# A change to a kernel

A Trainium2 kernel in raw Bass for eight cores. Each change is traced through the code before it is run; then its result is given, and at the end why.

## The inputs

From the reference program:

~~~python
D_MODEL = 1024
BATCH = 16
SEQ = 2048
DEPTH = 1
CHUNK = 64
CONV_CH = D_MODEL
CONV_WIDTH = 31
RET_HEADS = 4
RET_DK = D_MODEL // RET_HEADS
RET_DV = 2 * RET_DK
RET_QK = RET_HEADS * RET_DK
RET_V = RET_HEADS * RET_DV
FFN_HIDDEN = 2816
FFN_CONV_WIDTH = 3
PLE_DIM = 256
ROPE_BASE = 10000.0
LN_EPS = 1e-5
DEEPNORM_ALPHA = (2.0 * DEPTH) ** 0.25
DEEPNORM_BETA = (8.0 * DEPTH) ** -0.25
SPLIT_IDX = (
    CONV_CH,
    2 * CONV_CH,
    2 * CONV_CH + RET_QK,
    2 * CONV_CH + 2 * RET_QK,
    2 * CONV_CH + 2 * RET_QK + RET_V,
    2 * CONV_CH + 2 * RET_QK + 2 * RET_V,
    2 * CONV_CH + 2 * RET_QK + 2 * RET_V + D_MODEL,
)
IN_COLS = 2 * CONV_CH + 2 * RET_QK + 2 * RET_V + 2 * D_MODEL
def setup_inputs(seed: int = 0) -> dict:
    key = jax.random.key(seed)
    ks = jax.random.split(key, 32)
    f32 = jnp.float32
    L = DEPTH
    x = jax.random.normal(ks[0], (BATCH, SEQ, D_MODEL), f32)
    offsets = jax.random.randint(ks[1], (BATCH, 1), 0, 64) * CHUNK
    positions = (offsets + jnp.arange(SEQ, dtype=jnp.int32)[None, :]).astype(jnp.int32)
    p = jax.random.normal(ks[2], (DEPTH, BATCH, SEQ, PLE_DIM), f32)
    beta = DEEPNORM_BETA
    def gain(k, shape):
        return 1.0 + 0.05 * jax.random.normal(k, shape, f32)
    def small(k, shape):
        return 0.02 * jax.random.normal(k, shape, f32)
    return {
        'x': x,
        'positions': positions,
        'p': p,
        'ln0_g': gain(ks[3], (D_MODEL,)),
        'ln0_b': small(ks[4], (D_MODEL,)),
        'w_in': jax.random.normal(ks[5], (L, D_MODEL, IN_COLS), f32) * D_MODEL ** -0.5,
        'b_gate': small(ks[6], (L, 2, D_MODEL)),
        'conv_dw_w': jax.random.normal(ks[7], (L, CONV_WIDTH, CONV_CH), f32) * CONV_WIDTH ** -0.5,
        'conv_dw_b': small(ks[8], (L, CONV_CH)),
        'conv_ln_g': gain(ks[9], (L, CONV_CH)),
        'conv_ln_b': small(ks[10], (L, CONV_CH)),
        'w_conv_o': _xavier(ks[11], (L, CONV_CH, D_MODEL), beta),
        'b_conv_o': small(ks[12], (L, D_MODEL)),
        'ret_gn_g': gain(ks[13], (L, RET_HEADS, RET_DV)),
        'w_ret_o': _xavier(ks[14], (L, RET_V, D_MODEL), beta),
        'w_out': _xavier(ks[15], (L, D_MODEL, D_MODEL), beta),
        'ln1_g': gain(ks[16], (L, D_MODEL)),
        'ln1_b': small(ks[17], (L, D_MODEL)),
        'w_ffn_up': _xavier(ks[18], (L, D_MODEL, 2 * FFN_HIDDEN), beta),
        'ffn_dw_w': jax.random.normal(ks[19], (L, FFN_CONV_WIDTH, 2 * FFN_HIDDEN), f32) * FFN_CONV_WIDTH ** -0.5,
        'ffn_dw_b': small(ks[20], (L, 2 * FFN_HIDDEN)),
        'w_ffn_down': _xavier(ks[21], (L, FFN_HIDDEN, D_MODEL), beta),
        'w_ple': _xavier(ks[22], (L, PLE_DIM, D_MODEL), beta),
        'w_ple_gate': jax.random.normal(ks[23], (L, D_MODEL, D_MODEL), f32) * D_MODEL ** -0.5,
        'b_ple_gate': small(ks[24], (L, D_MODEL)),
        'ln2_g': gain(ks[25], (L, D_MODEL)),
        'ln2_b': small(ks[26], (L, D_MODEL)),
    }
~~~

## The kernel

This version passes the check below. Parts that the changes do not touch are left out, as marked.

~~~python
import contextlib
import numpy as np
import concourse.bass as bass
import concourse.mybir as mybir
from concourse.bass_utils import run_bass_kernel_spmd
F32 = mybir.dt.float32
BF16 = mybir.dt.bfloat16
I32 = mybir.dt.int32
AF = mybir.ActivationFunctionType
ALU = mybir.AluOpType
NCORES = 8
D = 1024
# ... lines 13 to 38 left out
WALL = _wall()
WIDX = {k: i for i, k in enumerate(WALL)}
NW = len(WALL)
# ... lines 42 to 44 left out
def _pack_wall(w_in, w_co, w_ro, w_out, w_up, w_dn, w_ple, w_pg):
    out = np.zeros((NW, 128, 2048), np.float32)
    for i, key in enumerate(WALL):
# ... lines 48 to 84 left out
def _pcol(name, n):
    PCOLS[name] = (sum(v[1] for v in PCOLS.values()), n)
# ... lines 87 to 89 left out
NP = sum(v[1] for v in PCOLS.values())
# ... lines 91 to 168 left out
def build_nc(nblk=NBLK):
# ... lines 170 to 172 left out
    pos_d = nc.dram_tensor("pos", [1, TOK], I32, kind="ExternalInput").ap()
    p_d = nc.dram_tensor("p", [TOK, 256], F32, kind="ExternalInput").ap()
    par_d = nc.dram_tensor("params", [128, NP], F32, kind="ExternalInput").ap()
    mk_d = nc.dram_tensor("mask", [128, H * 256], F32, kind="ExternalInput").ap()
    id_d = nc.dram_tensor("ident", [128, 128], F32, kind="ExternalInput").ap()
    gb_d = nc.dram_tensor("rowvecs", [7, D], F32, kind="ExternalInput").ap()
    wf_d = nc.dram_tensor("weights", [NW, 128, 2048], F32, kind="ExternalInput").ap()
    wb_d = nc.dram_tensor("weights_bf", [NW, 128, 2048], BF16).ap()
    cw_d = nc.dram_tensor("convw_bf", [4, 128, 2048], BF16).ap()
    hs_d = nc.dram_tensor("h_kept", [TOK, D], F32).ap()
    out_d = nc.dram_tensor("out", [TOK, D], F32, kind="ExternalOutput").ap()
    ROWV = {"g0": 0, "b0": 1, "g1": 2, "b1": 3, "g2": 4, "b2": 5, "bpg": 6}
    with contextlib.ExitStack() as st:
        def sb(name, shape, dt):
            return st.enter_context(nc.sbuf_tensor(name, shape, dt))
        def ps(name, shape, dt):
            return st.enter_context(nc.psum_tensor(name, shape, dt))
        def sem(name):
            return st.enter_context(nc.semaphore(name))
        PAR = sb("PAR", [128, NP], F32)
        BGH = sb("BGH", [128, 16], F32)
        MK = sb("MK", [128, H, 256], F32)
        IDB = sb("IDB", [128, 128], BF16)
        ID4 = sb("ID4", [128, 32], BF16)
        ONB = sb("ONB", [128, 128], BF16)
        NEGH = sb("NEGH", [128, 2], F32)
        GV = sb("GV", [128, D], F32)
        BV = sb("BV", [128, D], F32)
        SF = sb("SF", [128, H, 2, 512], F32)
        WR = sb("WR", [128, NSLOT, 2048], BF16)
        BB = sb("BB", [128, 8, TB], BF16)
        XFS = sb("XFS", [128, 10240], BF16)
        UM = sb("UM", [128, 8 * 544], BF16)
        UH = sb("UH", [128, 8, 30], BF16)
        CS = sb("CS", [128, 2, TB], F32)
        RET = sb("RET", [128, 23296], BF16)
        Y32 = sb("Y32", [128, 8, TB], F32)
        FR = sb("FR", [128, 8, TB], F32)
        BA = sb("BA", [128, 8, TB], BF16)
        T = sb("T", [128, 4, D], F32)
        ST = sb("ST", [128, 2, TB], F32)
        PT = sb("PT", [128, 2, TB], BF16)
        POSI = sb("POSI", [128, TB], I32)
        SMALL = sb("SMALL", [128, 320], F32)
        ZHT = sb("ZHT", [128, 88], F32)
        CORR = sb("CORR", [128, 2, NJ, 2], F32)
        PS = [ps("PS%d" % i, [128, 512], F32) for i in range(8)]
        XB = XFS[:, 0:4096].rearrange("p (t c) -> p t c", t=4)
        FC = XFS[:, 4096:8192].bitcast(F32).rearrange("p (s t) -> p s t", s=4)
        SBF = XFS[:, 8192:10240].rearrange("p (s d e) -> p s d e", s=2, d=2)
        U = UM[:].rearrange("p (f t) -> p f t", f=8)
        MIX = UM[:, 0:4096].rearrange("p (f t) -> p f t", f=8)
        RTT = RET[:, 0:8192].rearrange("p (e t) -> p e t", e=16)
        QT = RET[:, 8192:10240].rearrange("p (s d t) -> p s d t", s=2, d=2)
        KT = RET[:, 10240:11264].rearrange("p (d t) -> p d t", d=2)
        KZ = RET[:, 11264:12288].rearrange("p (t d) -> p t d", t=4)
        VV = RET[:, 12288:14336].rearrange("p (t e) -> p t e", t=4)
        GG = RET[:, 14336:18432].bitcast(F32).rearrange("p (t e) -> p t e", t=4)
        RN = RET[:, 18432:20480].bitcast(F32).rearrange("p (s e) -> p s e", s=2)
        RB = RET[:, 20480:22528].rearrange("p (t e) -> p t e", t=4)
        SD = RET[:, 22528:23296].rearrange("p (c i) -> p c i", c=2)
        HID = RET[:, 0:NJ * TB].rearrange("p (j t) -> p j t", j=NJ)
        URA = RET[:, 11264:11264 + 8640].rearrange("p (s g t) -> p s g t", s=4, g=4)
        URB = XFS[:, 0:8640].rearrange("p (s g t) -> p s g t", s=4, g=4)
        UR = [URA, URB]
        A2 = FR[:].rearrange("p (s a) t -> p s a t", s=4)
        FRB = FR[:].rearrange("p a t -> p (a t)").bitcast(BF16)
        TH = T[:].rearrange("p t c -> p (t c)").bitcast(BF16)
        YBS = [FRB[:, 0:4096].rearrange("p (f t) -> p f t", f=8), TH[:, 0:4096].rearrange("p (f t) -> p f t", f=8)]
        SQS = [FRB[:, 4096:8192].rearrange("p (f t) -> p f t", f=8), TH[:, 4096:8192].rearrange("p (f t) -> p f t", f=8)]
        REGION = {
            "t0": T[:, 0:2, :].rearrange("p t c -> p (t c)"), "t1": T[:, 2:4, :].rearrange("p t c -> p (t c)"),
            "s": SF[:, 2:4, :, :].rearrange("p h d e -> p (h d e)"),
            "r0": RET[:, 0:4096].bitcast(F32), "r1": RET[:, 4096:8192].bitcast(F32),
            "ra": RET[:, 11264:15360].bitcast(F32), "rb": RET[:, 15360:19456].bitcast(F32),
            "f0": FR[:, 0:4, :].rearrange("p a t -> p (a t)"), "f1": FR[:, 4:8, :].rearrange("p a t -> p (a t)"),
            "y0": Y32[:, 0:4, :].rearrange("p a t -> p (a t)"), "y1": Y32[:, 4:8, :].rearrange("p a t -> p (a t)"),
            "u": UM[:, 0:4096].bitcast(F32), "x": XFS[:, 0:4096].bitcast(F32)}
        STAGE = ("s y0 y1 r0 r1 ra rb s y0 y1 r0 r1 s y0 f0 f1 r0 r1 s t0 t1 r1 y0 y1 f0 f1 s r1 y0 y1 f0 f1 "
                 "y0 y1 f0 f1 u f0 f1 u f0 f1 u f0 f1 u ra rb u ra rb ra rb ra rb ra "
# ... lines 253 to 260 stand in the diff
        ZH = ZHT[:, :].rearrange("p (c t) -> p c t", c=44)
        COS = CS[:, 0, :]
        SIN = CS[:, 1, :]
        def pc(name, f=None, n=1):
            o, w = PCOLS[name]
            if f is None:
                return PAR[:, o:o + w]
            return PAR[:, o + f:o + f + n]
        def lnc(kind, tt, c, n=1):
            o = 128 + kind * 64 + tt * 16 + c
            return SMALL[:, o:o + n]
        def yc(n, c, k=1):
            o = (n % 2) * 64 + c
            return SMALL[:, o:o + k]
        P = Ring(nc, st, "ps", 8)
        def bank(key):
            return PS[P.slot(key)]
        def bankb(key):
            return PS[P.slot(key)][:].bitcast(BF16)
        c_par, c_mk, c_id = sem("par_here"), sem("mask_here"), sem("ident_here")
        ones_made, cw_made, cw_kept = sem("ones_made"), sem("conv_weights_made"), sem("conv_weights_kept")
        negh_made, id4_made = sem("negh_made"), sem("id4_made")
        st_here = {r: sem("stage_here_" + r) for r in REGION}
        act_cast, dve_cast = sem("act_cast"), sem("dve_cast")
        w_kept = [sem("w_kept%d" % i) for i in range(NSLOT)]
        w_full = [sem("w_full%d" % i) for i in range(NSLOT)]
        dn_used = sem("dn_used")
        x0_here = [sem("x0_here%d" % i) for i in range(4)]
        x_here = [sem("x_here%d" % i) for i in range(4)]
        h_gone = [sem("h_gone%d" % i) for i in range(4)]
        r_here = [sem("res_here%d" % i) for i in range(4)]
        o_gone = [sem("o_gone%d" % i) for i in range(4)]
        pos_here, p_here = sem("pos_here"), sem("p_here")
        gv_here, bv_here = sem("gv_here"), sem("bv_here")
        l_var = [sem("ln%d_var" % i) for i in range(3)]
        l_rs = [sem("ln%d_rstd" % i) for i in range(3)]
        l_norm = [sem("ln%d_norm" % i) for i in range(3)]
        h_made, xb_made, xb1_made, h1_made, o_made = sem("h_made"), sem("xb_made"), sem("xb1_made"), sem("h1_made"), sem("o_made")
        b1_mul = sem("ln1_scaled")
        e_made, e_gone = sem("end_made"), sem("end_gone")
        r_arg, r_cs = sem("rope_arg"), sem("rope_cs")
        rot_m, qk_made = sem("rot_mul"), sem("qk_made")
        sb0_made, sb1_made = sem("state_start_bf"), sem("state_mid_bf")
        y_var, y_rs, rb_made = sem("y_var"), sem("y_rstd"), sem("rb_made")
        cg_made, halo_u = sem("cg_tanh"), sem("halo_u")
        ur0_here = [sem("ur0_here%d" % i) for i in range(2)]
        ur_here = [sem("ur_here%d" % i) for i in range(2)]
        c_y, yb_made = sem("conv_y"), sem("conv_yb")
        ln_sd, ln_rs, c_norm, c_silu = sem("cln_sd"), sem("cln_rs"), sem("conv_norm"), sem("conv_silu")
        ta_made, tp_made, tb_made, mix_made = sem("ga_tanh"), sem("ga_plus"), sem("gb_tanh"), sem("mix_made")
        f_corr, f_acc, f_conv, f_silu, f_hid = sem("ffn_halo"), sem("ffn_acc"), sem("ffn_conv"), sem("ffn_silu"), sem("ffn_hid")
        g_tanh, t_add = sem("pgate_tanh"), sem("ple_add")
        v_step, p_step = sem("dve_step"), sem("pool_step")
        def first(b):
            return b % 4 == 0
        def last(b):
            return b % 4 == 3
        def nonfirst(b):
            return sum(1 for i in range(b) if not first(i))
        GSEQ, BSEQ = [("g0", 0)], [("b0", 0)]
        for b in range(nblk):
            if b > 0 and b + 1 < nblk:
                GSEQ.append(("g0", b + 1))
                BSEQ.append(("b0", b + 1))
            GSEQ += [("g1", b), ("bpg", b), ("g2", b)]
            BSEQ += [("b1", b), ("b2", b)]
        def gv_at(name, b):
            return gv_here, 16 * (GSEQ.index((name, b)) + 1)
        def bv_at(name, b):
            return bv_here, 16 * (BSEQ.index((name, b)) + 1)
        def g0_of(b):
            return 0 if b <= 1 else b
        wq = []
        wlast = []
        wslot = []
        wturn = []
        wprev = []
        staged = []
        loads = [0] * NSLOT
        owner = {}
        def stage_of(i):
            return REGION[STAGE[i]]
        def stage_full(i):
            return st_here[STAGE[i]], 16 * STAGE[:i + 1].count(STAGE[i])
        def stage_user(i):
            return max((k for k in range(i) if STAGE[k] == STAGE[i]), default=None)
        def by_dve(k):
            return JOBS[k][0] == 0 and WALL[JOBS[k][1]][0] == "uv"
        def cast_done(k):
            n = sum(1 for j in range(k + 1) if by_dve(j) == by_dve(k))
            return (dve_cast if by_dve(k) else act_cast), n
        def written_back(k):
            return JOBS[k][0] == 1 or JOBS[k][1] not in LATER
        def kept(k):
            s = wslot[staged[k]]
            return w_kept[s], 16 * sum(1 for j in range(k + 1) if written_back(j) and wslot[staged[j]] == s)
        def kept_by(i):
            return JOBS.index((1, i)) if i in LATER else i
        block = st.enter_context(nc.Block())
        @block.tensor
        def _(pe):
# ... lines 362 to 366 left out
            def chunk(b, name, kt, last):
                n = len(wq)
                s = n % NSLOT
                wq.append((b, name))
                wlast.append(last)
                wslot.append(s)
                wprev.append(owner.get(s))
                owner[s] = n
                k = len(staged)
                if k < len(JOBS) and WALL[JOBS[k][1]] == name and JOBS[k][0] == (k >= NW) and (k < NW or b == 1):
                    wturn.append(None)
                    staged.append(n)
                    pe.wait_ge(*cast_done(k))
                else:
                    loads[s] += 1
                    wturn.append(loads[s])
# ... lines 383 to 682 left out
        def slot_free(eng, n):
# ... lines 684 to 691 left out
            if p in staged and written_back(staged.index(p)):
                eng.wait_ge(*kept(staged.index(p)))
        @block.scalar
        def _(act):
            def cast(b, i):
                if (b, i) not in JOBS:
                    return
                k = JOBS.index((b, i))
# ... lines 700 to 799 left out
            def kz_out(b, h):
                key = ("kt", b, h)
                act.wait_ge(*P.full(key))
                kb = bankb(key).rearrange("p (c t d) -> p t c d", c=2, t=2)
                kz = KZ.rearrange("p (c t) d -> p t c d", c=2)
                act.activation(out=kz[:, 0, :, :], in_=kb[:, 0, :, :], func=AF.Copy, scale=pc("zs", 2 * h))
                act.activation(out=kz[:, 1, :, :], in_=kb[:, 1, :, :], func=AF.Copy, scale=pc("zs", 2 * h + 1)).then_inc(P.free_sem(key), 1)
            def ga_tanh(b, m):
                key = ("ga", b, m)
                act.wait_ge(*P.full(key))
                if m >= 4:
                    act.wait_ge(*P.freed(("co", b, m - 4)))
                act.activation(out=FC[:, m % 4, :], in_=bank(key)[:], func=AF.Tanh, scale=0.5, bias=BGH[:, m:m + 1]).then_inc(P.free_sem(key), 1)
            act.preload_act_table_set("silu_and_others")
            cast(0, 0)
            cast(0, 1)
            cast(0, 2)
            for tt in range(4):
                xt_out(0, tt)
            cast(0, 3)
            cast(0, 4)
            cast(0, 5)
            for f in range(8):
                conv_gate(0, f)
                if f % 2 == 1:
                    cast(0, 5 + f)
                    cast(0, 6 + f)
            rope(0)
            act.wait_ge(c_par, 16)
            act.wait_ge(*cast_done(13))
            for f in range(8):
                conv_out(0, f)
            conv_mean(0)
            conv_silu(0)
            for b in range(nblk):
                for h in range(H + 1):
                    if h >= 1:
                        if h == H:
                            ga_tanh(b, 0)
                            ga_tanh(b, 1)
                            cast(b, 38)
                        state_mid(b, h - 1)
                        y_norm(b, h - 1, 0)
                        y_norm(b, h - 1, 1)
                        if h == H:
                            cast(b, 39)
                            ga_tanh(b, 2)
                            ga_tanh(b, 3)
                            cast(b, 40)
                    for tt in range(4):
                        if h < H:
                            if tt < 2:
                                cast(b, 14 + 6 * h + tt)
                            v_out(b, h, tt)
                        else:
                            ga_tanh(b, 4 + tt)
                            cast(b, 41 + tt)
                        if h >= 1 and tt in (1, 2):
                            y_norm(b, h - 1, tt + 1)
                        if h == 0 and b > 0 and tt >= 2:
                            normalise(2, b - 1, tt - 2)
                    if h == H:
                        rt_out(b, h - 1)
                    if h == H:
                        cast(b, 45)
                    if h < H:
                        for tt in range(4):
                            g_out(b, h, tt)
                            if h == 0 and b > 0 and tt < 2:
                                normalise(2, b - 1, tt + 2)
                            if h >= 1 and tt == 1:
                                rt_out(b, h - 1)
                            if tt < 2:
                                cast(b, 16 + 6 * h + tt)
                        kz_out(b, h)
                        state_start(b, h)
                        cast(b, 18 + 6 * h)
                        cast(b, 19 + 6 * h)
                    if h in (2, 3) and b + 1 < nblk:
                        normalise(0, b + 1, 2 * (h - 2))
                        normalise(0, b + 1, 2 * (h - 2) + 1)
                if b == 0:
                    act.wait_ge(*cast_done(44))
                for m in range(8):
                    key = ("gb", b, m)
                    act.wait_ge(*P.full(key))
                    act.activation(out=FR[:, m, :], in_=bank(key)[:], func=AF.Tanh, scale=0.5, bias=BGH[:, 8 + m:9 + m]).then_inc(P.free_sem(key), 1)
                if b + 1 < nblk:
                    for tt in range(4):
                        xt_out(b + 1, tt)
                    for i in range(46, 56):
                        cast(b, i)
                    conv_gate(b + 1, 0)
                    conv_gate(b + 1, 1)
                    normalise(1, b, 0)
                    normalise(1, b, 1)
                    normalise(1, b, 2)
                    conv_gate(b + 1, 2)
                    conv_gate(b + 1, 3)
                    cast(b, 56)
                    normalise(1, b, 3)
                    h1t_out(b, 0)
                    h1t_out(b, 1)
                    conv_gate(b + 1, 4)
                    conv_gate(b + 1, 5)
                    cast(b, 58)
                    h1t_out(b, 2)
                    h1t_out(b, 3)
                    conv_gate(b + 1, 6)
                    conv_gate(b + 1, 7)
                    cast(b, 60)
                else:
                    for tt in range(4):
                        normalise(1, b, tt)
                    for tt in range(4):
                        h1t_out(b, tt)
                if not first(b):
                    act.wait_ge(f_corr, nonfirst(b) + 1)
                def silu(j):
                    act.wait_ge(f_conv, NJ * b + j + 1)
                    act.activation(out=A2[:, j % 4, 0, :], in_=A2[:, j % 4, 0, :], func=AF.Silu).then_inc(f_silu, 1)
                keep = b % 4 != 3
                for j in range(NJ):
                    for part in range(2):
                        c = 22 * part + j
                        key = ("up", b, j, part)
                        act.wait_ge(*P.full(key))
                        if j >= 4:
                            act.wait_ge(f_hid, NJ * b + j - 3)
                        ins = act.activation(out=A2[:, j % 4, part, :], in_=bank(key)[:], func=AF.Identity, bias=pc("fdb", c),
                                             scale=pc("fdw", c * 3 + 2))
                        if keep:
                            ins = act.activation(out=ZH[:, c, 0:2], in_=bank(key)[:, 510:512], func=AF.Copy)
                        ins.then_inc(f_acc, 1)
                    if j >= 1:
                        silu(j - 1)
                    if j % 2 == 1 and j < 16:
                        cast(b, 62 + j - 1)
                silu(NJ - 1)
                cast(b, 78)
                cast(b, 79)
                if b == 0:
                    act.wait_ge(*cast_done(79))
                if b + 1 < nblk:
                    for f in range(8):
                        conv_out(b + 1, f)
                        if f == 1:
                            cast(b, 80)
                key = ("pt", b)
                act.wait_ge(*P.full(key))
                act.activation(out=PT[:], in_=bankb(key).rearrange("p (k t) -> p k t", k=2), func=AF.Copy).then_inc(P.free_sem(key), 1)
                cast(b, 81)
                cast(b, 82)
                for i in range(8):
                    act.wait_ge(*P.freed(("pg", b, i // 4, i % 4)))
                    act.activation(out=FC[:, i % 4, :], in_=FC[:, i % 4, :], func=AF.Tanh, scale=0.5).then_inc(g_tanh, 1)
                    if i == 3 and b + 1 < nblk:
                        conv_mean(b + 1)
                    if i == 3:
                        cast(b, 83)
                    if i == 7:
                        for k in range(84, 89):
                            cast(b, k)
                if b + 1 < nblk:
                    conv_silu(b + 1)
                    rope(b + 1)
        @block.vector
        def _(dve):
# ... lines 968 to 1188 left out
            for b in range(nblk):
# ... lines 1190 to 1230 left out
                for m in range(8):
# ... lines 1232 to 1236 left out
                    if b == 0 and m == 0:
                        dve.wait_ge(*cast_done(48))
# ... lines 1239 to 1357 left out
        def _(pool):
# ... lines 1359 to 1430 left out
            def x_load(b, tt):
                if b == 1:
                    pool.wait_ge(h_gone[tt], 16)
                    pool.wait_ge(xb_made, tt + 1)
                    pool.wait_ge(*cast_done(19 + tt // 2))
# ... lines 1436 to 1465 left out
            pool.wait_ge(*cast_done(6))
# ... lines 1467 to 1498 left out
                    if b > 0 and h == 0:
                        out_make(b - 1, 0)
                        out_make(b - 1, 1)
                    if h == 1:
                        if b > 0:
                            out_make(b - 1, 2)
                            out_make(b - 1, 3)
                            if nxt:
                                pool.wait_ge(o_made, 4 * b)
                                load_g("g0")
                                load_b("b0")
                        if nxt:
                            x_load(b + 1, 0)
                            x_load(b + 1, 1)
                    if h == 2 and nxt:
                        x_load(b + 1, 2)
                        x_load(b + 1, 3)
                        rstd(0, b + 1, 0)
                        rstd(0, b + 1, 1)
                    if h == 3 and nxt:
                        rstd(0, b + 1, 2)
                        rstd(0, b + 1, 3)
                        h_make(b + 1, 0)
                        h_make(b + 1, 1)
                    if h == 4 and nxt:
                        h_make(b + 1, 2)
                        h_make(b + 1, 3)
                if nxt:
                    pool.wait_ge(h_made, 4 * (b + 2))
                load_g("g1")
                load_b("b1")
                rstd(1, b, 0)
                rstd(1, b, 1)
                rstd(1, b, 2)
                h1_add(b, 0)
                rstd(1, b, 3)
                for tt in range(1, 4):
                    h1_add(b, tt)
                pool.wait_ge(h1_made, 4 * (b + 1))
                load_g("bpg")
                load_b("b2")
                pool.wait_ge(c_norm, 8 * (b + 1))
                pool.dma_start(out=PL, in_=p_d[b * TB:(b + 1) * TB, :].rearrange("(t p) c -> p t c", p=128)).then_inc(p_here, 16)
                for j in range(NJ):
                    pool.wait_ge(f_silu, NJ * b + j + 1)
                    tt2(HID[:, j, :], A2[:, j % 4, 0, :], A2[:, j % 4, 1, :], ALU.mult).then_inc(f_hid, 1)
                pool.wait_ge(*P.freed(("pg", b, 1, 3)))
                load_g("g2")
            for tt in range(4):
                rstd(2, nblk - 1, tt)
            for tt in range(4):
                pool.wait_ge(o_gone[tt], 16 * (nblk - 1))
        @block.sync
        def _(sp):
            def shift_copy(b, i):
                if i == 0:
                    sp.wait_ge(halo_u, b + 1)
                    if b == 1:
                        sp.wait_ge(*cast_done(57))
                        sp.wait_ge(*cast_done(56))
                    sp.wait_ge(*P.full(("h1t", b - 1, 3)))
                if i % 16 == 0:
                    sp.wait_ge(*P.freed(("cv", b, 3 + 4 * (i // 16))))
                half, g, tap = i // 16, i // 4 % 4, i % 4
                sp.dma_start(out=UR[half][32 * tap:32 * tap + 32, :, g, :],
                             in_=U[32 * g:32 * g + 32, 4 * half:4 * half + 4, tap:tap + 540]).then_inc(ur_here[half], 16)
            def stage_load(k):
                again, i = JOBS[k]
                p = stage_user(k)
                if p is not None:
                    sp.wait_ge(*cast_done(p))
                if k in (14, 15):
                    sp.wait_ge(cw_kept, 16)
                    sp.wait_ge(*P.full(("dw", 0, 7)))
                if k in (19, 20):
                    sp.wait_ge(*P.full(("e", 0)))
                if k == NW:
                    sp.wait_ge(*P.full(("e", 1)))
                    sp.wait_ge(c_silu, 16)
                if k in (22, 23):
                    sp.wait_ge(c_silu, 8)
                if k == 36:
                    sp.wait_ge(*P.full(("dw", 0, 7)))
                if k in (46, 47) or (again and 44 <= i < 56):
                    sp.wait_ge(*P.freed(("rt", again, 3, 1)))
                if k in (58, 59):
                    sp.wait_ge(mix_made, 8)
                if again and 79 <= i < 80:
                    sp.wait_ge(*P.freed(("wo", 1, 3, 1)))
                if k == 80 or (again and i > 80):
                    for half in range(2):
                        sp.wait_ge(ur_here[half], 256 * (again + 1))
                if k in (81, 82, 83) or (again and i > 80):
                    sp.wait_ge(*P.full(("dw", again + 1, 7)))
                sp.dma_start(out=stage_of(k), in_=wf_d[i]).then_inc(st_here[STAGE[k]], 16)
            def write_back(k):
                if not written_back(k):
                    return
                s = wslot[staged[k]]
                sp.wait_ge(*cast_done(k))
                sp.dma_start(out=wb_d[JOBS[k][1]], in_=WR[:, s, :]).then_inc(w_kept[s], 16)
            def residual(b):
                for tt in range(4):
                    sp.wait_ge(h_gone[tt], 16 * (b + 1))
                    if b + 1 < nblk:
                        sp.wait_ge(h_gone[tt], 16 * (b + 2))
                        sp.wait_ge(xb_made, 4 * (b + 1) + tt + 1)
                    else:
                        sp.wait_ge(o_gone[tt], 16 * b)
                    r0 = b * TB + tt * 128
                    sp.dma_start(out=T[:, tt, :], in_=hs_d[r0:r0 + 128, :]).then_inc(r_here[tt], 16)
            def pos_load(b):
                if b > 0:
                    sp.wait_ge(r_arg, 2 * b)
                sp.dma_start(out=POSI[:], in_=pos_d[:, b * TB:(b + 1) * TB].partition_broadcast(128)).then_inc(pos_here, 16)
            sp.dma_start(out=PAR[:], in_=par_d).then_inc(c_par, 16)
            for tt in range(4):
                sp.dma_start(out=T[:, tt, :], in_=x_d[tt * 128:(tt + 1) * 128, :]).then_inc(x0_here[tt], 16)
            for tt in range(4):
                sp.wait_ge(x0_here[tt], 16)
            for i in range(7):
                stage_load(i)
            pos_load(0)
            sp.dma_start(out=MK[:].rearrange("p h i -> p (h i)"), in_=mk_d).then_inc(c_mk, 16)
            back = 0
            loaded = 7
            cast_seen = -1
            seen = set()
            first_read = set()
            for n, (b, name) in enumerate(wq):
                if wturn[n] is not None and name not in seen:
                    seen.add(name)
                    first_read.add((b, name))
            for n, (b, name) in enumerate(wq):
                s = wslot[n]
                if name == ("ro", 3):
                    residual(b)
                if name[0] in ("ug", "uv") and name[1] >= 3 and b + 1 < nblk:
                    k = 2 * (name[1] - 3) + (name[0] == "uv")
                    for i in range(2 * k, 2 * k + 2):
                        shift_copy(b + 1, i)
                if name == ("ple",) and b + 1 < nblk:
                    pos_load(b + 1)
                if wturn[n] is None:
                    i = staged.index(n)
                    if i >= loaded:
                        stage_load(i)
                        loaded = i + 1
                    p = stage_user(i)
                    cast_seen = max(cast_seen, i - 6, -1 if p is None else p)
                    while back <= cast_seen:
                        write_back(back)
                        back += 1
                    if i == 9:
                        for q in range(4):
                            sp.wait_ge(cw_made, q + 1)
                        sp.dma_start(out=cw_d.rearrange("n p c -> p n c"), in_=FRB.rearrange("p (n c) -> p n c", n=4)).then_inc(cw_kept, 16)
                    continue
                if n < staged[NW - 1]:
                    ahead = sum(1 for k in staged if k < n) + (2 if name[0] in ("cg", "cv") else 1)
                    while loaded < ahead:
                        stage_load(loaded)
                        loaded += 1
                while back < len(JOBS) and staged[back] < n:
                    write_back(back)
                    back += 1
                slot_free(sp, n)
# ... lines 1666 to 1683 left out
def kernel(**inp):
# ... lines 1685 to 1700 left out
    for c in range(NCORES):
        in_maps.append({
# ... lines 1703 to 1714 left out
~~~

## The check

Each version is built for the chip and then run in the instruction-level simulator with its race detector on. The run must end, and the outputs must be finite and agree with the reference within bounds. A version can fail by a data race, a semaphore race, a deadlock, NaN or inf, wrong values, a read of memory that it has not written, or a refusal by the build. The simulator fills memory that was never written with NaN and refuses most reads of bytes that still belong to an earlier tile.

## Change 1, to the kernel above

~~~diff
--- before.py
+++ after.py
@@ -253,8 +253,12 @@
                  "rb ra y0 y1 y0 y1 y0 y1 y0 y1 y0 y1 y0 y1 y0 y1 y0 y1 y0 y1 y0 y1 "
                  "y0 y1 u ra rb x u ra rb x u ra rb x u ra rb").split()
         assert len(STAGE) == NW
-        LATER = []
-        JOBS = [(0, i) for i in range(NW)]
+        LATER = [i for i in range(14, 44) if i % 3 == 2] + [i for i in range(44, 56) if i % 2 == 0] + [i for i in range(79, 95) if i % 2 == 1]
+        JOBS = [(0, i) for i in range(NW)] + [(1, i) for i in LATER]
+        AGAIN = [("f0 f1 y0 y1".split() if i < 36 else "f0 f1".split() if i < 44 else "ra rb".split() if i < 56 else
+                  "y0 y1".split() if i < 80 else "u ra rb x".split()) for i in LATER]
+        for k, regions in enumerate(AGAIN):
+            STAGE.append(regions[sum(1 for r in AGAIN[:k] if r == regions) % len(regions)])
         assert len(STAGE) == len(JOBS)
         CWB = FRB.rearrange("p (n c) -> p n c", c=32)
         PL = ST[:, 0, :].bitcast(BF16).rearrange("p (t c) -> p t c", t=4)
~~~

### Trace

1. The single hunk alters the builder's tables only.
   - `LATER` goes from empty to 24 weight indices: 14, 17, ..., 41 (10), then 44, 46, ..., 54 (6), then 79, 81, ..., 93 (8).
   - `JOBS` gains `(1, i)` for each, numbers 95 to 118.
   - `STAGE` gains a region per new job, touching f0, f1, y0, y1, ra, rb, u, x and their `st_here` semaphores.
   - Through `written_back`, `kept` and `chunk`, it also touches `w_kept`, `act_cast` and the write-backs.

2. Do the lengths agree? The printed `STAGE` rows hold 32, 24, 22 and 17 names, so NW = 95. With 24 appended there are 119 regions and 119 jobs. `assert len(STAGE) == len(JOBS)` holds.

3. The regions by hand:
   - 14 f0, 17 f1, 20 y0, 23 y1, 26 f0, 29 f1, 32 y0, 35 y1.
   - 38 f0, 41 f1.
   - 44 ra, 46 rb, 48 ra, 50 rb, 52 ra, 54 rb.
   - 79 y0.
   - 81 u, 83 ra, 85 rb, 87 x, 89 u, 91 ra, 93 rb.

   No new SBUF is taken and each region is 2048 fp32 per partition. Job numbers: 14 is 95, 38 is 103, 41 is 104, 44 is 105, 46 is 106, 79 is 111.

4. Is a deferred weight read from `wb_d` before it is written? `written_back(k)` is false for its first job and true for the second. `chunk` takes the second job only when `JOBS[k][0] == (k >= NW) and (k < NW or b == 1)`, so block 1 stages again from `wf_d`, and later blocks read the copy. The reload lines after `slot_free` are left out, but `kept_by` maps i to the second job.

5. Are f0 and y0 free for job 95 onward? `if k == NW:` waits for `P.full(("e", 1))` and `c_silu` 16, that is, block 1's convolution statistics and its eight silu steps. SP issues in order, so jobs 96 to 98 inherit this. Reuse waits `cast_done(p)` of `stage_user`. The early regions close there.

6. Job 105, weight 44, region ra (RET columns 11264 to 15359: KZ, VV and the first part of GG). SP runs `if k in (46, 47) or (again and 44 <= i < 56): sp.wait_ge(*P.freed(("rt", again, 3, 1)))`. With again = 1 it cannot issue until bank `("rt", 1, 3, 1)` has been freed.

7. Where does ACT need that load? At b = 1, h = H = 4, the `tt` loop runs `ga_tanh(b, 4 + tt)` and `cast(b, 41 + tt)`: 41, 42, 43, 44. Of these, (1, 41) and (1, 44) are in `JOBS`; 42 and 43 return. So at tt = 3 ACT enters `cast(1, 44)`. The cast reads ra, so it must follow `st_here_ra` from job 105. Its own wait line is left out.

8. Where is the rt bank freed? The printed order is the end of the `tt` loop, then `if h == H: rt_out(b, h - 1)`, then `cast(b, 45)`. `rt_out(1, 3)` therefore comes after `cast(1, 44)` on the same in-order ACT stream. Its other call, at `tt == 1` with h < H, gives heads 0 to 2 only. Does some earlier ACT call evacuate head 3? None is printed.

9. Is `rt_out` what frees `("rt", 1, 3, 1)`? Its body is left out. Its printed neighbour `kz_out` frees its own key by `.then_inc(P.free_sem(key), 1)` on ACT, and its name and place match. If so, SP's load of job 105 waits for `rt_out(1, 3)`, which stands behind `cast(1, 44)`, which waits for job 105. The cycle closes within two queues, whatever PE does.

10. Why did block 0 escape it? Weight 44 was staged in f1 and 45 in u; the first jobs carrying the rt wait are 46 and 47, cast only after `rt_out`, beside `xt_out(b + 1, tt)`. The new table gives ra to 44, two casts earlier. That explains why the passing version is unaffected.

11. Other places. ACT's waits before rewriting FR and Y32, `cast_done(44)` and `cast_done(79)`, are under `if b == 0`. In block 1, casts 41 and 79 read f1 and y0 before `FR[:, m, :]` and `conv_out` write there, on the same engine, a weaker worry than step 9. Weights 81 to 93 wait for `ur_here` 512 and `P.full(("dw", 2, 7))`; their cast placements are partly left out.

12. Ranking: the cycle around job 105 would be met on every schedule in block 1, provided ACT's `rt_out` frees that bank; the same-engine reuse comes second. The forecast is a hang, with the unseen body of `rt_out` as the remaining doubt.

Verdict before the run: it deadlocks (chance of passing: 30 in 100).

### Result

The version deadlocked.

~~~text
DeadlockException: Deadlock detected!
simulate(): machine quiescent with 5 timeline(s) still parked — deadlock:
  Core 0: SP waits for ACT, ACT waits for SP.
  Core 0: SP is stuck at I-34927 (EventSemaphore, just before kernel.py:1597): ps_free4 (Sem112) is 48 and must be >= 49. ACT I-21030 (Activation, kernel.py:802) would add 1, but comes 9 instructions after I-21021, where ACT is stuck; 192 more instructions would add to it.
  Core 0: ACT is stuck at I-21021 (EventSemaphore, just before kernel.py:707): stage_here_ra (Sem129) is 176 and must be >= 192. SP I-34928 (DMACopy, kernel.py:1597) would add 16, but comes 1 instruction after I-34927, where SP is stuck; 4 more instructions would add to it.
  Core 0: DVE is stuck at I-26093 (EventSemaphore, just before kernel.py:981): ps_full1 (Sem101) is 50 and must be >= 51. PE I-4042 (Matmult, kernel.py:591) would add 1, but comes 83 instructions after I-3959, where PE is stuck; 190 more instructions would add to it.
  Core 0: PE is stuck at I-3959 (EventSemaphore, just before kernel.py:391): ps_free3 (Sem111) is 48 and must be >= 49. ACT I-21027 (Activation, kernel.py:802) would add 1, but comes 6 instructions after I-21021, where ACT is stuck; 192 more instructions would add to it.
  Core 0: PL is stuck at I-32384 (EventSemaphore, just before kernel.py:1375): ln1_var (Sem177) is 4 and must be >= 5. DVE I-26148 (BNStatsAggregate, kernel.py:986) would add 1, but comes 55 instructions after I-26093, where DVE is stuck; 27 more instructions would add to it.
~~~

## Trying a fix

Steps 6 to 9 found it. SP waits before line 1597 for `ps_free4` 49, which ACT's I-21030 at line 802 would give; ACT waits nine instructions earlier for `stage_here_ra` 192, which SP's I-34928 would give. Weight 44 therefore needs a region free before `rt_out(1, 3)`, as f1 was in block 0.

~~~diff
--- before.py
+++ after.py
@@ -256,5 +256,5 @@
         LATER = [i for i in range(14, 44) if i % 3 == 2] + [i for i in range(44, 56) if i % 2 == 0] + [i for i in range(79, 95) if i % 2 == 1]
         JOBS = [(0, i) for i in range(NW)] + [(1, i) for i in LATER]
-        AGAIN = [("f0 f1 y0 y1".split() if i < 36 else "f0 f1".split() if i < 44 else "ra rb".split() if i < 56 else
+        AGAIN = [("f0 f1 y0 y1".split() if i < 36 else "f0 f1".split() if i < 46 else "ra rb".split() if i < 56 else
                   "y0 y1".split() if i < 80 else "u ra rb x".split()) for i in LATER]
         for k, regions in enumerate(AGAIN):
@@ -883,6 +883,6 @@
                         normalise(0, b + 1, 2 * (h - 2))
                         normalise(0, b + 1, 2 * (h - 2) + 1)
-                if b == 0:
-                    act.wait_ge(*cast_done(44))
+                if b < 2:
+                    act.wait_ge(*cast_done(JOBS.index((b, 44))))
                 for m in range(8):
                     key = ("gb", b, m)
@@ -943,6 +943,6 @@
                 cast(b, 78)
                 cast(b, 79)
-                if b == 0:
-                    act.wait_ge(*cast_done(79))
+                if b < 2:
+                    act.wait_ge(*cast_done(JOBS.index((b, 79))))
                 if b + 1 < nblk:
                     for f in range(8):
~~~

Weight 44 becomes the third user of the f0/f1 pair and takes f0 after weight 38, whose cast comes earlier on ACT. Its load no longer waits for the rt bank; 46 starts at ra, after `rt_out`. The two extended waits order ACT's casts before it rewrites FR and Y32 in block 1, and those casts are already issued, so neither wait can close a cycle. The main risk is a later race or deadlock, around weights 81 to 93, that this hang hid. Chance of passing: 73 in 100.

The patched version deadlocked.

~~~text
DeadlockException: Deadlock detected!
simulate(): machine quiescent with 5 timeline(s) still parked — deadlock:
  Core 0: SP waits for ACT, ACT waits for SP.
  Core 0: SP is stuck at I-34929 (EventSemaphore, just before kernel.py:1597): ps_free4 (Sem112) is 48 and must be >= 49. ACT I-21030 (Activation, kernel.py:802) would add 1, but comes 9 instructions after I-21021, where ACT is stuck; 192 more instructions would add to it.
  Core 0: ACT is stuck at I-21021 (EventSemaphore, just before kernel.py:707): stage_here_f0 (Sem131) is 160 and must be >= 176. SP I-34930 (DMACopy, kernel.py:1597) would add 16, but comes 1 instruction after I-34929, where SP is stuck.
[cut]
~~~

### A second try, on top of the first

The first try had the right cause, but its patch fell short. It moved weight 44 from ra to f0 and left `stage_load`'s condition, which tests the weight index and not the region: `if k in (46, 47) or (again and 44 <= i < 56)`. Job 105 has again = 1 and i = 44, so SP still waits before line 1597 for `ps_free4` 49, likely the count of `P.freed(("rt", 1, 3, 1))`. ACT's I-21030 would give it, nine instructions after I-21021. There ACT, in `cast(1, 44)`, waits for `stage_here_f0` 176, which SP's next instruction I-34930 would give. The wait protects ra and rb, which lie in RET, and f0 lies in FR. With weight 44 in f0, the first repeated job in ra is 106, weight 46, so the bound has to start at 46. SP already waits for f0's earlier user through `stage_user`.

~~~diff
--- before.py
+++ after.py
@@ -1584,5 +1584,5 @@
                 if k == 36:
                     sp.wait_ge(*P.full(("dw", 0, 7)))
-                if k in (46, 47) or (again and 44 <= i < 56):
+                if k in (46, 47) or (again and 46 <= i < 56):
                     sp.wait_ge(*P.freed(("rt", again, 3, 1)))
                 if k in (58, 59):
~~~

Job 105 now waits only for `cast_done` of job 103, weight 38, cast earlier on ACT, so SP can issue it and ACT can pass on to `rt_out(1, 3)`. FR has no printed user between block 1's convolution statistics and the gb tanh, which now waits for cast 44. Weights 46 to 54 keep the rt wait and are cast after `rt_out`. What remains is a fault in the later jobs, weights 79 to 93, that neither run reached. Chance of passing: 77 in 100.

The patched version passed the check.

The run confirms that the cycle is gone once the region and the index bound move together; the patched version was not run on a chip. This cures the fault, and all 24 weights stay deferred. Weight 44 gives up `ra`, and its load now follows weight 38's cast. The two `if b < 2:` waits were not run alone, so their need is unproven.

The first forecast's "no longer waits for the rt bank" is false: the bound still began at 44. The last one's "no printed user" is false too: jobs 95, 96, 99, 100, 103 and 104 stage weights in FR in that span.

## Why change 1 failed

The deciding rule comes from the code and the messages: two in-order queues, each stopped on a count that the other would add only later in its own order. Those waits would hang a chip as well.

The rt wait in `stage_load` goes by weight index, not by region, so a region and its guard have to move together. Before the change, 44 was staged in `f1` and only in block 0, and 46 and 47, which carry that wait, are cast after `rt_out`.

The trace in hindsight. Steps 6 to 9 decided it, and they hold.

Step 9 rested on the left-out body of `rt_out`, and step 7 on the left-out wait in `cast`. The first message settles both: ACT is stuck on `stage_here_ra`, and a later ACT activation would free the bank.

Step 11's same-engine reuse by casts 41 and 79 was left as a weaker worry, and the failing version never got far enough to test it. The patched version keeps both reuses and orders them: the wait for the later cast of 44 covers 41, and the other wait covers 79. No run shows whether either wait is needed.

To carry over. When a weight's staging moves to a new region, compare the event that frees the region with the place of that weight's cast in the casting engine's order: a load that waits for something issued after the cast closes a cycle. Where the wait is chosen by weight index, move its bound with the region.
